# A change to a kernel

A Trainium2 kernel in raw Bass. Each change is traced through the code before it is run; then its result is given, and at the end why.

## The inputs

From the reference program:

~~~python
D_MODEL = 2048
BATCH = 1
SEQ = 512
DEPTH = 1
DEC_BATCH = 8
DEC_SEQ = 1
PAST_LEN = 256
PAGE_SIZE = 128
HEAD_DIM = 128
N_HEADS = D_MODEL // 256
N_KV = N_HEADS // 4
GQA_R = N_HEADS // N_KV
D_NSA = N_HEADS * HEAD_DIM
D_GM = D_MODEL // 2
SGU_GROUPS = D_GM // 128
SGU_GW = D_GM // SGU_GROUPS
CHUNK = 128
CMP_LEN = 32
CMP_STRIDE = 16
SEL_LEN = 64
N_SEL = 16
WINDOW = 512
N_BUCKETS = 32
MAX_DIST = 128
D_FF = 4 * D_MODEL
QBLOCK = 128
EPS = 1e-6
NEG = -1e30
FORCE = 1e6
N_IN = 2 * D_GM + D_NSA + 3 * 2 * N_KV * HEAD_DIM + 3 * N_HEADS + 2 * D_MODEL
kernel_name = 'hybrid_gmlp_nsa_decode_step'
_drawn_inputs = setup_inputs
def setup_inputs(seed: int = 0) -> dict:
    key = jax.random.key(seed)
    ks = jax.random.split(key, 32)
    n_pages = PAST_LEN // PAGE_SIZE
    n_pool = (5 * DEC_BATCH * n_pages) // 4
    win_buf = min(WINDOW, PAST_LEN)
    nrm = lambda k, shape, scale: jax.random.normal(k, shape, jnp.float32) * scale
    gain = lambda k, shape: 1.0 + 0.02 * jax.random.normal(k, shape, jnp.float32)
    page_table = jax.random.permutation(ks[0], n_pool)[:DEC_BATCH * n_pages]
    page_table = page_table.reshape(DEC_BATCH, n_pages).astype(jnp.int32)
    return {
        'x_prompt': nrm(ks[1], (BATCH, SEQ, D_MODEL), 1.0),
        'x_sample': nrm(ks[2], (DEC_BATCH, DEC_SEQ, D_MODEL), 1.0),
        'cache_cmp_kv': nrm(ks[3], (DEPTH, n_pool, PAGE_SIZE, 2, N_KV, HEAD_DIM), 1.0),
        'cache_sel_kv': nrm(ks[4], (DEPTH, n_pool, PAGE_SIZE, 2, N_KV, HEAD_DIM), 1.0),
        'state_win_kv': nrm(ks[5], (DEPTH, DEC_BATCH, win_buf, 2, N_KV, HEAD_DIM), 1.0),
        'page_table': page_table,
        'rel_bias': nrm(ks[6], (N_BUCKETS, N_HEADS), 0.5),
        'g_mix_norm': gain(ks[7], (DEPTH, D_MODEL)),
        'w_in': nrm(ks[8], (DEPTH, D_MODEL, N_IN), D_MODEL ** -0.5),
        'g_sgu': gain(ks[9], (DEPTH, D_GM)),
        'w_sgu': nrm(ks[10], (DEPTH, SGU_GROUPS, CHUNK, CHUNK), 0.5 * CHUNK ** -0.5),
        'b_sgu': 1.0 + nrm(ks[11], (DEPTH, SGU_GROUPS, CHUNK), 0.1),
        'g_q': gain(ks[12], (DEPTH, HEAD_DIM)),
        'g_k': gain(ks[13], (DEPTH, 3, HEAD_DIM)),
        'pos_cmp_k': nrm(ks[14], (DEPTH, CMP_LEN, HEAD_DIM), 0.1),
        'w_cmp_k': nrm(ks[15], (DEPTH, CMP_LEN, HEAD_DIM, HEAD_DIM), (CMP_LEN * HEAD_DIM) ** -0.5),
        'pos_cmp_v': nrm(ks[16], (DEPTH, CMP_LEN, HEAD_DIM), 0.1),
        'w_cmp_v': nrm(ks[17], (DEPTH, CMP_LEN, HEAD_DIM, HEAD_DIM), (CMP_LEN * HEAD_DIM) ** -0.5),
        'w_proj_gmlp': nrm(ks[18], (DEPTH, D_GM, D_MODEL), D_GM ** -0.5),
        'w_proj_nsa': nrm(ks[19], (DEPTH, D_NSA, D_MODEL), D_NSA ** -0.5),
        'w_out': nrm(ks[20], (DEPTH, D_MODEL, D_MODEL), D_MODEL ** -0.5),
        'g_mlp_norm': gain(ks[21], (DEPTH, D_MODEL)),
        'w_up': nrm(ks[22], (DEPTH, D_MODEL, D_FF), D_MODEL ** -0.5),
        'w_down': nrm(ks[23], (DEPTH, D_FF, D_MODEL), D_FF ** -0.5),
    }
def setup_inputs(seed=0):
    import zlib
    import numpy as np
    out = dict(_drawn_inputs(seed))
    spreads = {}
    factors = {'g_mix_norm': 2.73,
     'g_sgu': 2.832,
     'g_q': 8.0,
     'g_k': 8.0,
     'pos_cmp_k': 8.0,
     'g_mlp_norm': 3.158}
    for name, (base, spread) in spreads.items():
        noise = np.random.default_rng([zlib.crc32(name.encode()), seed]).standard_normal(out[name].shape)
        drawn = base * np.exp(spread * noise) if base else spread * noise
        out[name] = jnp.asarray(drawn.astype(out[name].dtype))
    for name, factor in factors.items():
        out[name] = (out[name] * factor).astype(out[name].dtype)
    return out
~~~

## The kernel

This version passes the check below. Parts that the changes do not touch are left out, as marked.

~~~python
from contextlib import ExitStack, contextmanager
import numpy as np
import concourse.bass as bass
from concourse import mybir
F32 = mybir.dt.float32
F32R = mybir.dt.float32r
I32 = mybir.dt.int32
ALU = mybir.AluOpType
ACT = mybir.ActivationFunctionType
P = 128
D_MODEL, SEQ, DEC, PAST, PAGE = 2048, 512, 8, 256, 128
HD, NH, NKV, REP = 128, 8, 2, 4
# ... lines 13 to 15 left out
EPS = 1e-6
NEG = -1e30
NB = 32
TOK = SEQ + DEC
HT = TOK // 2
KT = D_MODEL // P
CH = 4
CK = KT // CH
CW = CK * P
MB = D_MODEL // P
NCH = SEQ // P
NPG = PAST // PAGE
U_CMP, U_KV, U_Q, U_VU, U_GATE = 0, 4, 12, 20, 36
U_PROJ = U_GATE + 2 * MB
U_OUT = U_PROJ + MB
U_FF = U_OUT + MB
UNITS = U_FF
G_FF = 4 * P
NG = D_FF // G_FF
KP = KT // 2
BW = KP * P
NP = 7
A_HALF = NP * HT
BLOCKS = 2 * NP + MB // 2
READS = 6 + MB
B11, T4, B21, B22, T1, T3, T2 = range(NP)
TIMES = (B11, B21, T2, T1, T3, B22, T4)
BANKS = ((0, 2, 0, 1, 0, 1, 0), (4, 2, 4, 5, 4, 5, 4))
# ... lines 44 to 50 stand in the diff
FIRST_W = {0: 0, 1: 2, 3: 1, 4: 3}
L_ALL = SEQ + DEC * PAST
W_ALL = L_ALL // STRIDE
KVT_W = L_ALL + CMP_LEN
W_PROMPT = (SEQ - CMP_LEN) // STRIDE + 1
W_SAMPLE = (PAST - CMP_LEN) // STRIDE + 1
W_USED = W_ALL
CJ = 8
NREL = 640
N_GATE = 3 * NH
X_SEL, X_WIN = 32, 64
X_ROWS = X_WIN + 1
def seen(i):
    return (P * (i + 1) - CMP_LEN) // STRIDE + 1
class Steps:
    def __init__(self, eng, sem):
        self.eng, self.sem, self.n, self.local = eng, sem, 0, 0
    def did(self, ins):
        ins.then_inc(self.sem, 1)
        self.local += 1
        self.n = self.n + 1
        self.eng.wait_ge(self.sem, self.n)
    @contextmanager
    def loop(self, first, last, per):
        with self.eng.Fori(first, last) as i:
            before, start = self.local, self.n
            self.n = start + (i - first) * per
            yield i
# ... lines 79 to 81 left out
def build(nc, t):
    with ExitStack() as ctx:
# ... lines 84 to 100 left out
        w_hi = new("w_hi", [P, CH, CW], F32R)
        w_lo = new("w_lo", [P, CH, CW], F32R)
# ... lines 103 to 117 left out
        g_mlp = gains[:, 16:32]
# ... lines 119 to 191 left out
        at_t = at("at_t", [P, KP, 2 * A_HALF], f2, F32R)
        x_home = at("x_home", [P, KP - 1, 2 * A_HALF], f2)
        x_back = at("x_back", [P, MB + 1, TOK], f2)
        o1 = f2 + 4 * (KP - 1) * 2 * A_HALF
# ... lines 196 to 198 left out
        acc_x = at("acc_x", [P, TOK], o2)
        x2_14 = at("x2_14", [P, TOK], o2 + 4 * TOK)
        x2_15 = at("x2_15", [P, TOK], f2 - 8 * TOK - 32)
        x_sq = at("x_sq", [P, TOK], f2 - 4 * TOK - 32)
        ops = at("ops", [P, NP, HT], f1)
        y_acc = at("y_acc", [P, MB, TOK], o1 + 8 * A_HALF)
        o3 = o1 + 8 * A_HALF + 4 * MB * TOK
        ops_15 = at("ops_15", [P, NP, HT], o3)
# ... lines 207 to 216 left out
        assert o4 == f2 - 8 * TOK - 32 and o4 + 12 * HT + 32 <= f2
        p1_c = at("p1_c", [P, HT], o4)
        p5_c = at("p5_c", [P, HT], o4 + 4 * HT + 16)
        u2_c = at("u2_c", [P, HT], o4 + 8 * HT + 32)
# ... lines 221 to 223 left out
        aux = nc.alloc_psum_tensor("aux", [P, 4, 512], F32)
# ... lines 225 to 233 left out
        chunk_done = sem("chunk_done")
        mm_read = sem("mm_read")
# ... lines 236 to 249 left out
        norm_base = sem("norm_base")
        norm_guess = sem("norm_guess")
        z_made = mm_read
# ... lines 253 to 295 left out
        x2_squared = sem("x2_squared")
        at_src, at_hi, at_ready = sem("at_src"), sem("at_hi"), sem("at_ready")
# ... lines 298 to 304 left out
        ff_copied, ff_read = sem("ff_copied"), sem("ff_read")
# ... lines 306 to 308 left out
        def carry(eng):
            if eng is nc.vector:
# ... lines 311 to 321 left out
        def pair(v):
            return mm[:, 2 * v:2 * v + 2, 0:HT]
        def halves(ap):
            return ap.rearrange("p (a b) -> p a b", a=2)
        def bank(n):
            return (mm if n < 4 else aux)[:, n % 4, 0:HT]
        def down_banks(u):
            n = DOWN_BANKS[u % 4]
            return (mm if n < 4 else aux)[:, n % 4:n % 4 + 2, 0:HT]
        def ring_hi(i):
            n = HI_RING[i]
# ... lines 333 to 337 left out
        def source(i):
            if i >= 2 * NP:
                return w_raw[:, DOWN_SLOT[(i - 2 * NP) % 4], :]
            b = i % NP
            return w_sum[:, :] if b in (2, 5) else w_raw[:, (0, 1, None, 2, 0, None, 3)[b], :]
        def x2_of(j, p):
            if type(j) is int and j == KP - 1:
                return (x2_14, x2_15)[p][:, :]
# ... lines 346 to 348 left out
        N_NORM_K, N_NORM_C, N_NORM_V, N_NORM_X2 = 1, 9, 14, 15
# ... lines 350 to 353 left out
        def _(sp_):
# ... lines 355 to 365 left out
            with sp_.Fori(2, UNITS // 2) as i:
# ... lines 367 to 372 left out
            for n in range(4):
                sp_.wait_ge(lo_split, 4 * (UNITS - 2) + 2 * n + 2)
                load(t["w_ff"][n], n)
            def loads(g, ahead):
                o = BLOCKS * g
                for r in range(2):
                    for s, n in ((ff_sum, 1), (ff_lo, 2), (ff_lo, 0), (ff_lo, 3)):
                        sp_.wait_ge(s, 8 * g + 4 * r + 4 if s is ff_sum else o + NP * r + {2: 4, 0: 5, 3: 7}[n])
                        load(t["w_ff"][16 * g + 4 + (n if r == 0 else 4 + DOWN_SLOT.index(n))], n)
                for k in range(8 if ahead else 4):
                    n = DOWN_SLOT[k % 4]
                    sp_.wait_ge(ff_lo, o + 2 * NP + k + 1)
# ... lines 385 to 393 left out
        def _(pe):
            def unit(u, ah, al, ready, need, hooks=(), before=None, projections=False,
# ... lines 396 to 399 left out
                for c in range(CH):
                    pe.wait_ge(lo_split, 4 * n + c + 1)
                    pe.wait_ge(ready, need(c))
                    if projections:
                        v = c // 2
                        if c % 2 == 0:
                            pe.wait_ge(mm_read, 2 * n - U_PROJ - 1 + v)
                    else:
                        v = u[1]
                        if c == 0 and type(n) is int and n < 4:
                            pe.wait_ge(first_read, n - 1)
                        elif c == 0:
                            pe.wait_ge(mm_read, before(u) if before else n - 1)
                    first = c % 2 == 0 if projections else c == 0
                    final = c % 2 == 1 if projections else c == CH - 1
                    for k in range(CK):
                        kt = CK * c + k
                        wh, wl = w_hi[:, c, k * P:(k + 1) * P], w_lo[:, c, k * P:(k + 1) * P]
                        for w, a, part in ((wh, ah, 0), (wh, al, 1), (wl, ah, 2)):
                            for h in range(2):
                                last = pe.matmul(mm[:, 2 * v + h, 0:HT], w, a[:, kt, h * HT:(h + 1) * HT],
                                                 start=first and k == 0 and part == 0,
                                                 stop=final and k == CK - 1 and part == 2)
                    last.then_inc(chunk_done, 1)
                    if c < len(hooks) and hooks[c]:
                        hooks[c]()
            def norm_sum(n, src=None, made=None):
                src = sq if src is None else src
                pe.wait_ge(*(made or (squared, n)))
                pe.wait_ge(norm_base, n)
                for h in range(2):
                    last = pe.matmul(aux[:, h, 0:HT], ones[:, :], src[:, h * HT:(h + 1) * HT],
                                     start=True, stop=True)
                last.then_inc(summed, 1)
# ... lines 434 to 460 left out
            def x_sum():
                pe.wait_ge(x_added, 1)
                for h in range(2):
                    last = pe.matmul(aux[:, h, 0:HT], ones[:, :], x_two[:, 0, h * HT:(h + 1) * HT],
                                     start=True, stop=True)
                last.then_inc(summed, 1)
            def first_units():
# ... lines 468 to 470 left out
                for n in range(2 * CH):
                    c, u = n // 2, n % 2
                    pe.wait_ge(lo_split, n + 1)
                    for k in range(CK):
# ... lines 475 to 477 left out
                        wh, wl = w_hi[:, n % CH, k * P:(k + 1) * P], w_lo[:, n % CH, k * P:(k + 1) * P]
                        for w, a, part in ((wh, a_hi, 0), (wh, a_lo, 1), (wl, a_hi, 2)):
                            for h in range(2):
                                last = pe.matmul(mm[:, 2 * u + h, 0:HT], w, a[:, kt, h * HT:(h + 1) * HT],
                                                 start=kt == 0 and part == 0, stop=kt == KT - 1 and part == 2)
                    last.then_inc(chunk_done, 1)
# ... lines 484 to 487 left out
            for j in range(4):
                unit(straight(U_KV + 2 * j), a_hi, a_lo, a_ready, x_need,
                     [None, turn_v(j - 1) if j else None, turn_pages(2 * j)])
                unit(straight(U_KV + 2 * j + 1), a_hi, a_lo, a_ready, x_need,
                     [None, lambda: norm_sum(N_NORM_K + j), turn_pages(2 * j + 1)])
# ... lines 493 to 510 left out
            def gate_sums():
# ... lines 512 to 514 left out
                for kt in range(KT):
                    for part, a in enumerate((a_hi, a_lo)):
                        for h in range(2):
                            last = pe.matmul(aux[0:2 * N_GATE, 2 + h, 0:HT], wg_parts[:, kt, :],
                                             a[:, kt, h * HT:(h + 1) * HT],
# ... lines 520 to 538 left out
            for h in range(NH):
                unit(straight(U_Q + h), a_hi, a_lo, a_ready, x_need,
                     [None, turn_v(3) if h == 0 else (lambda: norm_sum(n_norm_q(h - 1))),
# ... lines 542 to 582 left out
            def smp_turn_probs(b):
                def go():
                    pe.wait_ge(smp_probs, b + 1)
                    i8 = ident[0:NH, 0:NH]
                    for br in range(2):
                        for k in range(NPG):
                            dst, src = aux[:, 0, (2 * br + k) * NH:(2 * br + k + 1) * NH], sp[:, br, k * P:(k + 1) * P]
                            if br == 0 and k == 0:
                                pe.matmul(dst, src, i8, start=True, stop=True)
                            else:
                                pe.transpose(dst, src, i8)
# ... lines 594 to 612 left out
            smp_pair(0, [lambda: norm_sum(n_norm_q(NH - 1)), turn_windows,
# ... lines 614 to 617 left out
            norm_sum(N_NORM_V, acc_v, (v_acc, GRP))
# ... lines 619 to 670 left out
                with pe.Fori(REP * g, REP * (g + 1)) as h:
                    for i in range(NCH):
                        u = (U_GATE // 2 + 2 * h + i // 2, i % 2)
                        unit(u, a_hi, a_lo, a_ready, x_need,
                             [None, (None, None, turn_group(h), mix_group(h))[i],
                              turn_probs(g, h, i), attend(g, h, i)], first_hook=scores(g, h, i))
            with pe.Fori(0, MB // 2) as i:
                for p in range(2):
                    unit((U_PROJ // 2 + i, p), a_hi, a_lo, a_ready, lambda c: KT + CK * (c + 1),
                         projections=True)
            late = lambda u: num(u) + MB - 1
            with pe.Fori(0, MB // 2) as i:
                for p in range(2):
                    unit((U_OUT // 2 + i, p), b_hi, b_lo, b_ready, x_need, before=late)
            def product(g, i, js=range(KP)):
                r, b = divmod(i, NP)
                for j in js:
                    wh = ring_hi(i)[:, j // 4, (j % 4) * P:(j % 4 + 1) * P]
                    wl = ring_lo(i)[:, j // 4, (j % 4) * P:(j % 4 + 1) * P]
                    o = TIMES[b] * HT
                    for w, e, part in ((wh, o, 0), (wh, A_HALF + o, 1), (wl, o, 2)):
                        last = pe.matmul(bank(BANKS[r][b]), w, at_t[:, j, e:e + HT],
                                         start=FRESH[b] and j == 0 and part == 0, stop=j == KP - 1 and part == 2,
                                         skip_group_check=not FRESH[b])
                if KP - 1 in js:
                    last.then_inc(ff_used, 1)
            def up_rest(g, r):
# ... lines 698 to 705 stand in the diff
                        pe.wait_ge(ff_read, READS * g + 3 * r + 2)
                    product(g, i)
            def up_pair(g, r):
                pe.wait_ge(ff_lo, BLOCKS * g + NP * r + 1)
                if type(g) is int and g == 0:
                    pe.wait_ge(norm_base, N_NORM_X2 + 1)
                else:
                    pe.wait_ge(ff_read, READS * g - 1 + r)
                product(g, NP * r)
                pe.wait_ge(ff_lo, BLOCKS * g + NP * r + 2)
                if r == 1:
                    pe.wait_ge(ff_read, READS * g + 1)
                product(g, NP * r + 1)
                up_rest(g, r)
            def up_first():
                pe.wait_ge(ff_lo, 1)
                pe.wait_ge(at_ready, KP - 1)
                pe.wait_ge(mm_read, U_OUT + MB + MB - 1)
# ... lines 724 to 734 stand in the diff
                i = 2 * NP + u // 2
                for kt in kts:
                    if u < 2:
                        pe.wait_ge(fb_ready, 4 * g + kt + 1)
                    wh, wl = (x(i)[:, u % 2, kt * P:(kt + 1) * P] for x in (ring_hi, ring_lo))
                    for w, a, part in ((wh, fb_hi, 0), (wh, fb_lo, 1), (wl, fb_hi, 2)):
                        for h in range(2):
                            last = pe.matmul(bank(o + h), w, a[:, kt, h * HT:(h + 1) * HT],
                                             start=kt == 0 and part == 0, stop=kt == 3 and part == 2)
                if 3 in kts:
                    last.then_inc(ff_used if u % 2 else ff_out, 1)
            def down_group(g):
                pe.wait_ge(ff_lo, BLOCKS * g + 2 * NP + 1)
                down_part(g, 0, (0, 1))
                pe.wait_ge(ff_read, READS * g + 4)
                down_part(g, 1, (0, 1))
                for kt in (2, 3):
                    for u in range(2):
                        down_part(g, u, (kt,))
                for u in range(2, MB):
                    if u % 2 == 0:
                        pe.wait_ge(ff_lo, BLOCKS * g + 2 * NP + u // 2 + 1)
                    if u < 4:
                        pe.wait_ge(ff_copied, 8 * g + 4 * (u - 1))
                    pe.wait_ge(ff_read, READS * g + {2: 3, 3: 6}.get(u, 3 + u))
                    down_part(g, u, range(4))
            up_first()
# ... lines 762 to 768 left out
        def _(act):
            steps = Steps(act, act_step)
            run = act.activation
            def hi(u, c):
# ... lines 773 to 775 left out
                if not (type(n) is int and n == 0):
                    act.wait_ge(chunk_done, 4 * n - 3 + c)
                run(w_hi[:, c, :], raw(u, c), ACT.Copy).then_inc(hi_split, 1)
            def beside(u, jobs=(), first=None):
                if first:
                    first()
                for c in range(CH):
# ... lines 783 to 785 left out
            def guess(n, w=TOK):
                act.wait_ge(norm_base, n + 1)
                steps.did(run(nr[:, 0:w], na[:, 0:w], ACT.Ln))
                steps.did(run(nr[:, 0:w], nr[:, 0:w], ACT.Exp, scale=-0.5))
                run(nq[:, 0:w], nr[:, 0:w], ACT.Square).then_inc(norm_guess, 1)
            act.dma_start(gains[:, 0:44], t["gains"]).then_inc(gains_loaded, 16)
            act.wait_ge(cell_set, 1)
            run(small[:, 172:173], small[:, 173:174], ACT.Copy)
            act.wait_ge(gains_loaded, 16)
            def first_hi(n):
# ... lines 796 to 798 left out
                if n >= CH:
                    act.wait_ge(chunk_done, n - CH + 1)
                run(w_hi[:, n % CH, :], raw((0, u), c), ACT.Copy).then_inc(hi_split, 1)
            def x_hi(kt):
# ... lines 803 to 805 left out
                run(a_hi[:, kt, :], x_raw[:, kt, :], ACT.Copy, scale=g_mix[:, kt:kt + 1]).then_inc(act_hi, 1)
# ... lines 807 to 812 left out
            def x_square(kt):
                run(x_two[:, kt, :], x_raw[:, kt, :], ACT.Square).then_inc(x_squared, 1)
            x_chunk(0)
            for c in range(1, CH):
# ... lines 817 to 819 left out
            for kt in range(2 * CH - 2, KT):
# ... lines 821 to 824 left out
            def square(n, u, src):
                act.wait_ge(z_made, num(u) + 1)
                act.wait_ge(summed, n)
                run(sq[:, :], src, ACT.Square).then_inc(squared, 1)
            def v_rows(j):
                act.wait_ge(v_turned, j + 1)
                run(v_row[:, j, :, :], aux[:, 2, :].rearrange("p (k d) -> p k d", k=NCH), ACT.Copy
# ... lines 832 to 844 left out
            def wg_hi():
                act.wait_ge(wg_loaded, 16)
                run(wg_parts[:, :, 0:N_GATE], wg_raw[:, :, :], ACT.Copy).then_inc(wg_hi_made, 1)
            def gates_tanh():
                act.wait_ge(gz_made, 1)
                run(gz[:, :, :], gz[:, :, :], ACT.Tanh, scale=0.5).then_inc(gz_tanh, 1)
            def square_windows():
                act.wait_ge(kc_made, 1)
                act.wait_ge(summed, N_NORM_C)
                run(sq[:, 0:NKV * W_USED], kc_t[:, :, :].rearrange("p g w -> p (g w)"), ACT.Square
# ... lines 855 to 864 left out
            def smp_exps(b):
                act.wait_ge(smp_max, b + 1)
                for n, w in enumerate((PAST + 1, PAST + 1, W_SAMPLE)):
                    last = run(sp[:, n, 0:w], sp[:, n, 0:w], ACT.Exp, bias=mn[0:NH, n:n + 1],
                               accum_out=ls[0:NH, GATE_OF[n]:GATE_OF[n] + 1])
                last.then_inc(smp_exp, 1)
            def smp_ks_in(b):
                act.wait_ge(smp_kturned, 2 * b + 1)
                run(ks_t[:, :, 0:PAST], aux[:, 0, :].rearrange("p (g k) -> p g k", g=NKV), ACT.Copy,
                    scale=g_k[:, 1:2]).then_inc(smp_ks, 1)
            def gelu(b, p, dst):
                act.wait_ge(z_made, U_VU + 2 * b + p + 1)
                run(dst[:, b, :], z[:, p, :], ACT.Gelu_apprx_tanh).then_inc(z_read, 1)
# ... lines 878 to 880 left out
            def copy_queries(h):
                act.wait_ge(scored, NCH * h)
                run(q_h[:, :], q_t[:, h, 0:SEQ], ACT.Copy).then_inc(q_copied, 1)
# ... lines 884 to 896 left out
            def exps(a, i):
                act.wait_ge(s_max, a + 1)
                for n, (x, w) in enumerate(((p_s, P * (i + 1)), (p_w, P * (i + 1)), (p_c, seen(i)))):
                    last = run(x[:, 0:w], x[:, 0:w], ACT.Exp, bias=mn[:, n:n + 1],
                               accum_out=ls[:, GATE_OF[n]:GATE_OF[n] + 1])
                last.then_inc(s_exp, 1)
            def probs_out(a, i):
                act.wait_ge(p_turned, a + 1)
                run(pt_sel[:, 0:i + 1, :], aux[:, 0, 0:P * (i + 1)].rearrange("p (k q) -> p k q", k=i + 1),
                    ACT.Copy).then_inc(pt_sel_made, 1)
            def copy_values(h):
                act.wait_ge(v_normed, 1)
                act.wait_ge(aux3_read, 6 * h)
                run(v_g[:, :], v_t[:, h, :], ACT.Copy).then_inc(v_copied, 1)
            def mixed(kt):
                act.wait_ge(chunk_done, CH * (U_PROJ - 1) + kt // CK + 1)
                src = u_t[:, kt, :] if kt < GRP else q_t[:, kt - GRP, :]
                run(a_hi[:, kt, :], src, ACT.Copy).then_inc(act_hi, 1)
# ... lines 915 to 917 left out
            def head(h, ahead, extra=None):
                for i in range(NCH):
# ... lines 920 to 930 left out
                    run(z[:, i % 2, :], z[:, i % 2, :], ACT.Tanh, scale=0.5).then_inc(g_tanh, 1)
# ... lines 932 to 938 left out
            for c in range(1, CH):
                mixed_chunk(c)
            def split_hi(count, dst, src, func=ACT.Copy):
                act.wait_ge(act_src, count)
                run(dst, src, func).then_inc(act_hi, 1)
            with act.Fori(0, MB // 2) as i:
                for p in range(2):
                    beside((U_PROJ // 2 + i, p))
                    split_hi(1 + 2 * i + p, b_hi[:, 2 * i + p, :], cm[:, :])
            def operands_hi(j):
                act.wait_ge(at_src, 5 * j + 5)
                for p in range(2):
                    act.wait_ge(x2_stored[p], 16 * j + 16)
                act.wait_ge(x2_squared, 2 * j + 2)
                run(at_t[:, j, 0:A_HALF], ops[:, :, :].rearrange("p a b -> p (a b)"), ACT.Copy).then_inc(at_hi, 1)
            def ff_hi_in(g, i, free=None):
                b = i % NP
                if i >= 2 * NP:
                    k = i - 2 * NP
                    act.wait_ge(ff_loaded[DOWN_SLOT[k % 4]], 16 * (4 * g + 3 + k // 4))
                elif b in (0, 1, 6):
                    act.wait_ge(ff_loaded[(0, 1, 3)[min(b, 2)]], 16 * (4 * g + 1 + i // NP))
                else:
                    act.wait_ge(ff_sum, 8 * g + 4 * (i // NP) + {2: 2, 3: 3, 4: 1, 5: 4}[b])
                act.wait_ge(*(free or (ff_used, BLOCKS * g + HI_LAST[i] + 1)))
                run(ring_hi(i), fold(source(i)), ACT.Copy).then_inc(ff_hi, 1)
            for p in range(2):
                beside((U_OUT // 2, p))
            with act.Fori(1, MB // 2 - 1) as i:
                beside((U_OUT // 2 + i, 0), [None, None, lambda: operands_hi(i - 1)])
# ... lines 969 to 982 stand in the diff
                if r == 1 and n < 2:
                    act.wait_ge(ff_read, READS * g + (1, 3)[n])
                dst = (p1_c[:, :], u2_c[:, :], p5_c[:, :], c_out[r][1][:, 0:HT])[n]
                run(dst, bank(BANKS[r][(0, 0, 3, 0)[n]]), ACT.Copy).then_inc(ff_copied, 1)
            def hidden_hi(g, n):
                act.wait_ge(ff_h, 4 * g + n + 1)
                run(fb_hi[:, n, :], c_out[n // 2][n % 2][:, :], ACT.Copy).then_inc(ff_bhi, 1)
            def x2_guess():
                act.wait_ge(norm_base, N_NORM_X2 + 1)
                steps.did(run(y_acc[:, 1, :], y_acc[:, 0, :], ACT.Ln))
                steps.did(run(y_acc[:, 1, :], y_acc[:, 1, :], ACT.Exp, scale=-0.5))
                run(y_acc[:, 2, :], y_acc[:, 1, :], ACT.Square).then_inc(norm_guess, 1)
            def ff_group(g, ahead):
                first = type(g) is int and g == 0
                for n in range(BLOCKS):
                    if n == 2 * NP:
                        copy(g, 1, 3)
                        hidden_hi(g, 3)
                    elif n == NP:
                        copy(g, 0, 3)
                    elif n % NP in (1, 3, 4) and n < 2 * NP:
                        copy(g, n // NP, {1: 0, 3: 1, 4: 2}[n % NP])
                    if n < BLOCKS - 2:
                        if not (first and n == 0):
                            ff_hi_in(g, n + 2)
                    elif ahead:
                        ff_hi_in(g + 1, n + 2 - BLOCKS)
                    if first and n == 5:
# ... lines 1011 to 1016 stand in the diff
            with act.Fori(1, NG - 1) as g:
                ff_group(g, True)
            ff_group(NG - 1, False)
            for p in range(2):
                act.wait_ge(z_stored[p], 16 * (U_Q // 2))
        @block.vector
        def _(dve):
            steps = Steps(dve, dve_step)
            def lo(u, c):
                n = num(u)
                dve.wait_ge(hi_split, 4 * n + c + 1)
                dve.tensor_tensor(w_lo[:, c, :], raw(u, c), w_hi[:, c, :].bitcast(F32), ALU.subtract
                                  ).then_inc(lo_split, 1)
            def beside(u, jobs=(), first=None):
                if first:
                    first()
                for c in range(CH):
                    lo(after(u), c)
                    if c < len(jobs) and jobs[c]:
                        jobs[c]()
            def mean(n, count, w=None):
                dve.wait_ge(summed, n + 1)
                dst, src = (halves(na[:, :]), aux[:, 0:2, 0:HT]) if w is None else (na[:, 0:w], aux[:, 0, 0:w])
                dve.tensor_scalar(dst, src, 1.0 / count, EPS, ALU.mult, ALU.add).then_inc(norm_base, 1)
            def newton(n, dst, w=TOK):
                dve.wait_ge(norm_guess, n + 1)
                steps.did(dve.scalar_tensor_tensor(nq[:, 0:w], nq[:, 0:w], -0.5, na[:, 0:w], ALU.mult, ALU.mult))
                steps.did(dve.scalar_tensor_tensor(dst, nq[:, 0:w], 1.5, nr[:, 0:w], ALU.add, ALU.mult))
            def scale_out(u, dst):
                dve.wait_ge(chunk_done, CH * num(u) + CH)
                dve.tensor_tensor(halves(dst), pair(u[1]), halves(rstd[:, :]), ALU.mult).then_inc(mm_read, 1)
# ... lines 1048 to 1055 left out
            def first_lo(n):
                dve.wait_ge(hi_split, n + 1)
                dve.tensor_tensor(w_lo[:, n % CH, :], raw((0, n % 2), n // 2), w_hi[:, n % CH, :].bitcast(F32),
                                  ALU.subtract).then_inc(lo_split, 1)
            def x_lo(kt):
                dve.wait_ge(act_hi, kt + 1)
                dve.scalar_tensor_tensor(a_lo[:, kt, :], x_raw[:, kt, :], g_mix[:, kt:kt + 1],
                                         a_hi[:, kt, :].bitcast(F32), ALU.mult, ALU.subtract).then_inc(a_ready, 1)
            for c in range(CH):
# ... lines 1065 to 1077 left out
            def first_copy(u):
                dve.wait_ge(chunk_done, 2 * CH - 1 + u)
                dve.tensor_copy(halves(z[:, u, :]), pair(u)).then_inc(first_read, 1)
            def first_scale(u):
                dve.wait_ge(first_read, u + 1)
                dve.tensor_tensor(z[:, u, :], z[:, u, :], rstd[:, :], ALU.mult).then_inc(mm_read, 1)
# ... lines 1084 to 1115 left out
            for j in range(4):
# ... lines 1117 to 1124 left out
                dve.wait_ge(mm_read, n + 2)
                dve.tensor_copy(v_new[:, j, :], z[:, 1, SEQ:TOK])
            def wg_lo():
                dve.wait_ge(wg_hi_made, 1)
                dve.tensor_tensor(wg_parts[:, :, N_GATE:2 * N_GATE], wg_raw[:, :, :],
                                  wg_parts[:, :, 0:N_GATE].bitcast(F32), ALU.subtract).then_inc(wg_split, 1)
            def compressed(kv, dst, made):
# ... lines 1132 to 1134 left out
                dve.tensor_scalar(dst[:, :, :], src[:, :, 0:W_USED], vs_tmp[:, kv:kv + 1], None, ALU.add
                                  ).then_inc(made, 1)
            def gates_in():
                dve.wait_ge(gates_summed, 1)
                dve.tensor_tensor(halves(g_t[:, :]), aux[0:2 * N_GATE, 2:4, 0:HT],
                                  halves(rstd[0:2 * N_GATE, :]), ALU.mult).then_inc(g_t_made, 1)
# ... lines 1141 to 1208 left out
            def smp_keys_in(b):
# ... lines 1210 to 1212 left out
                for br, dst in enumerate((ks_t, kw_t)):
                    dve.tensor_copy(dst[:, :, PAST:PAST + 1], k_t[:, 2 * br:2 * br + 2, bass.ds(SEQ + b, 1)])
# ... lines 1215 to 1231 left out
            def smp_divide(b):
# ... lines 1233 to 1236 left out
                for n, cut, dst in ((0, slice(0, PAST), None), (1, slice(0, PAST), None), (2, slice(0, W_SAMPLE), None),
                                    (0, slice(PAST, PAST + 1), X_SEL), (1, slice(PAST, PAST + 1), X_WIN)):
                    out = sp[:, n, cut] if dst is None else sp[:, 2, dst:dst + 1]
# ... lines 1240 to 1333 left out
            def mixed_chunk(c):
                for kt in range(CK * c, CK * (c + 1)):
                    src = u_t[:, kt, :] if kt < GRP else q_t[:, kt - GRP, :]
                    dve.wait_ge(act_hi, KT + kt + 1)
                    dve.tensor_tensor(a_lo[:, kt, :], src, a_hi[:, kt, :].bitcast(F32), ALU.subtract
                                      ).then_inc(a_ready, 1)
            def head(h, extra=()):
                for i in range(NCH):
                    a = NCH * h + i
                    u = (U_GATE // 2 + 2 * h + i // 2, i % 2)
                    more_jobs = extra[i] if i < len(extra) else [None] * CH
                    jobs = [[lambda: divide(h, a, i)], [lambda: group(h, i)] if i >= 2 else [],
                            [lambda: probs_out(a, i)], []]
                    for c in range(CH):
# ... lines 1348 to 1355 left out
            dve.wait_ge(gates_made, 1)
            dve.wait_ge(pads_set, 1)
            head(0, [[None, None, v_norm, lambda: v_scaled(1, 2)],
                     [lambda: v_scaled(2, 3), lambda: v_scaled(3, 5), lambda: v_scaled(5, 6), v_norm_end],
                     [None, None, None, smp_gating]])
            with steps.loop(1, REP, 16) as h:
                head(h)
            with steps.loop(REP, NH - 1, 16) as h:
                head(h)
            head(NH - 1, [[None] * CH] * 3 + [[lambda: mixed_chunk(0), None, None, None]])
            dve.wait_ge(aux3_read, 6 * NH)
            for c in range(1, CH):
                mixed_chunk(c)
            with dve.Fori(0, MB // 2) as i:
                for p in range(2):
                    m = 2 * i + p
                    u = (U_PROJ // 2 + i, p)
                    n = num(u)
                    def first():
                        dve.wait_ge(g_loaded[p], 16 * i + 16)
                        dve.tensor_tensor(halves(ca[:, :]), pair(0), halves(g_in[:, p, 0, :]), ALU.mult
                                          ).then_inc(mm_read, 1)
                    beside(u, [None, first])
                    dve.wait_ge(chunk_done, CH * n + CH)
                    dve.tensor_tensor(halves(cb[:, :]), pair(1), halves(g_in[:, p, 1, :]), ALU.mult).then_inc(mm_read, 1)
                    dve.wait_ge(mm_read, 2 * n - U_PROJ + 2)
                    dve.tensor_tensor(cm[:, :], ca[:, :], cb[:, :], ALU.add).then_inc(act_src, 1)
                    dve.wait_ge(act_src, m + 1)
# ... lines 1384 to 1404 stand in the diff
                                  at_t[:, j, 0:A_HALF].bitcast(F32), ALU.subtract).then_inc(at_ready, 1)
            def x2_sum(i, p):
                u = (U_OUT // 2 + i, p)
                dve.wait_ge(x_in_loaded[p], 16 * i + 16)
                dve.wait_ge(chunk_done, CH * num(u) + CH)
                dve.tensor_tensor(halves(x2_of(i, p)), pair(p), halves(x2_of(i, p)), ALU.add).then_inc(mm_read, 1)
            for p in range(2):
                beside((U_OUT // 2, p))
                x2_sum(0, p)
            with dve.Fori(1, MB // 2 - 1) as i:
                beside((U_OUT // 2 + i, 0), [lambda: operands_in(i - 1), None, None, lambda: operands_lo(i - 1)])
                x2_sum(i, 0)
                beside((U_OUT // 2 + i, 1))
                x2_sum(i, 1)
            beside((U_OUT // 2 + MB // 2 - 1, 0), [lambda: operands_in(KP - 2), None, None, lambda: operands_lo(KP - 2)])
            x2_sum(MB // 2 - 1, 0)
            def ff_lo_in(g, i, made=None):
                dve.wait_ge(ff_hi, made or BLOCKS * g + i + 1)
                if not (type(g) is int and g == 0 and i < 2):
                    dve.wait_ge(ff_used, BLOCKS * g + i - 1)
                dve.tensor_tensor(ring_lo(i), fold(source(i)), ring_hi(i).bitcast(F32), ALU.subtract).then_inc(ff_lo, 1)
            def w_sums(g, r, n):
                n_raw = 16 * (4 * g + 1 + r)
                a11, a12, a21, a22 = (w_raw[:, s, :] for s in range(4))
                if n == 0:
                    dve.wait_ge(ff_loaded[2], n_raw)
                    dve.tensor_tensor(a11, a11, a21, ALU.subtract).then_inc(ff_sum, 1)
                if n == 1:
                    dve.wait_ge(ff_loaded[3], n_raw)
                    dve.wait_ge(ff_sum, 8 * g + 4 * r + 1)
                    dve.tensor_tensor(w_sum[:, :], a22, a11, ALU.subtract).then_inc(ff_sum, 1)
                if n == 2:
                    dve.tensor_tensor(a21, a21, a22, ALU.add).then_inc(ff_sum, 1)
                if n == 3:
                    dve.wait_ge(ff_sum, 8 * g + 4 * r + 2)
                    dve.tensor_tensor(w_sum[:, :], a12, w_sum[:, :], ALU.subtract).then_inc(ff_sum, 1)
            def c_in(g, r, n):
                dst = (c_out[r][0][:, 0:HT], c_out[r][1][:, HT:TOK], c_out[r][0][:, HT:TOK])[n]
                dve.wait_ge(ff_used, BLOCKS * g + NP * r + (2, 5, 6)[n])
                dve.wait_ge(ff_copied, 8 * g + 4 * r + (1, 3, 2)[n])
                dve.tensor_tensor(dst, bank(BANKS[r][(1, 4, 5)[n]]), (p1_c, p5_c, u2_c)[n][:, :], ALU.add
# ... lines 1446 to 1452 left out
            def hidden_lo(g, n):
                dve.wait_ge(ff_bhi, 4 * g + n + 1)
                dve.tensor_tensor(fb_lo[:, n, :], c_out[n // 2][n % 2][:, :], fb_hi[:, n, :].bitcast(F32), ALU.subtract
                                  ).then_inc(fb_ready, 1)
            def y_in(g, u, first=False):
                dve.wait_ge(ff_used if u % 2 else ff_out,
                            BLOCKS * g + 2 * NP + u // 2 + 1 if u % 2 else MB // 2 * g + u // 2 + 1)
                y = halves(y_acc[:, u, :])
                if first:
                    if u == 0:
                        dve.wait_ge(r_stored, 16)
                    dve.tensor_copy(y, down_banks(u)).then_inc(ff_read, 1)
                else:
                    dve.tensor_tensor(y, down_banks(u), y, ALU.add).then_inc(ff_read, 1)
            def y_out(u):
                y = y_acc[:, u, :]
                dve.wait_ge(ff_read, READS * (NG - 1) + 6 + u + 1)
                if u == 0:
                    dve.wait_ge(r_back, 16)
                steps.did(dve.tensor_tensor(y, y, x_back[:, MB, :], ALU.mult))
                if u % 2 == 0:
                    dve.wait_ge(x2_back[u // 2], 16)
                dve.tensor_tensor(y, y, x_back[:, u, :], ALU.add).then_inc(y_done, 1)
            def x2_base():
                dve.wait_ge(summed, N_NORM_X2 + 1)
                dve.tensor_scalar(halves(y_acc[:, 0, :]), aux[:, 0:2, 0:HT], 1.0 / D_MODEL, EPS, ALU.mult, ALU.add
                                  ).then_inc(norm_base, 1)
            def x2_scale():
                base, r, q, r2 = (y_acc[:, n, :] for n in range(4))
                dve.wait_ge(norm_guess, N_NORM_X2 + 1)
                steps.did(dve.scalar_tensor_tensor(q, q, -0.5, base, ALU.mult, ALU.mult))
                steps.did(dve.scalar_tensor_tensor(r, q, 1.5, r, ALU.add, ALU.mult))
                dve.tensor_tensor(r2, r, r, ALU.mult).then_inc(r_made, 1)
            def first_pair():
                ff_lo_in(0, 0)
# ... lines 1488 to 1508 stand in the diff
                if first:
                    first_pair()
                else:
                    ff_lo_in(g, i + 1)
                    w_sums(g, r, 1)
                    if r == 0:
                        y_in(g - 1, MB - 1, type(g) is int and g == 1)
                    else:
                        hidden(g, 0)
                    ff_lo_in(g, i + 2)
                    w_sums(g, r, 2)
                ff_lo_in(g, i + 3)
                w_sums(g, r, 3)
                c_in(g, r, 0)
                ff_lo_in(g, i + 4)
                if first:
                    x2_base()
                if r == 1:
                    hidden(g, 1)
                    hidden_lo(g, 0)
                ff_lo_in(g, i + 5)
                if r == 1:
                    hidden_lo(g, 1)
                ff_lo_in(g, i + 6)
                c_in(g, r, 1)
                ff_lo_in(g, i + 7)
                if r == 0:
# ... lines 1536 to 1541 left out
            def ff_group(g, final=False):
                first = type(g) is int and g == 0
# ... lines 1544 to 1548 left out
                for k in range(MB // 2):
                    if k < MB // 2 - 1:
                        ff_lo_in(g, 2 * NP + k + 1)
                    elif not final:
                        ff_lo_in(g + 1, 0)
# ... lines 1554 to 1567 left out
        def _(pool):
# ... lines 1569 to 1674 left out
            with pool.Fori(0, MB // 2) as i:
                for p in range(2):
                    pool.wait_ge(mm_read, U_PROJ + 2 * (2 * i + p) - 2)
                    pool.dma_start(g_in[:, p, :, :], merge_d.rearrange("(m t) p n -> m p t n", t=2)[2 * i + p]
                                   ).then_inc(g_loaded[p], 16)
            pool.wait_ge(mm_read, U_OUT + MB)
            pool.wait_ge(b_ready, MB)
            steps.did(pool.memset(acc_x[:, :], 0.0))
            def x_in(i, p):
                pool.dma_start(x2_of(i, p), t["x_t"][2 * i + p]).then_inc(x_in_loaded[p], 16)
            def x2_spill(i, p):
                m = 2 * i + p
                pool.wait_ge(mm_read, U_OUT + MB + m + 1)
                if not (type(i) is int and i == 0):
                    pool.wait_ge(x2_stored[p], 16 * i)
                pool.dma_start(x2_d[m], x2_of(i, p)).then_inc(x2_stored[p], 16)
                if not (type(i) is int and i == MB // 2 - 1):
                    x_in(i + 1, p)
                if not (type(m) is int and m == 0):
                    pool.wait_ge(x2_squared, m)
                carry(nc.gpsimd)
                steps.did(pool.tensor_tensor(x_sq[:, :], x2_of(i, p), x2_of(i, p), ALU.mult))
                pool.tensor_tensor(acc_x[:, :], acc_x[:, :], x_sq[:, :], ALU.add).then_inc(x2_squared, 1)
# ... lines 1698 to 1712 left out
            pool.wait_ge(ff_used, BLOCKS * (NG - 1) + 2 * NP)
# ... lines 1714 to 1720 left out
def _layout(a):
# ... lines 1722 to 1740 left out
    w_up = up.reshape(KP, 2, P, D_FF // P // 2, 2, P).transpose(3, 4, 1, 2, 0, 5).reshape(NG, 8, P, BW)
# ... lines 1742 to 1791 left out
~~~

## The check

Each version is built for the chip and then run in the instruction-level simulator with its race detector on. The run must end, and the outputs must be finite and agree with the reference within bounds. A version can fail by a data race, a semaphore race, a deadlock, NaN or inf, wrong values, a read of memory that it has not written, or a refusal by the build. The simulator fills memory that was never written with NaN and refuses most reads of bytes that still belong to an earlier tile.

## Change 1, to the kernel above

~~~diff
--- before.py
+++ after.py
@@ -44,7 +44,7 @@
 FRESH = (True, True, False, True, False, False, False)
 DOWN_BANKS = (6, 2, 0, 4)
 DOWN_SLOT = (1, 2, 0, 3)
-HI_RING = (0, 1, 2) * 6 + (1, 0, 1, 2)
+HI_RING = (0, 2, 1) * 6 + (2, 0, 2, 1)
 HI_LAST = tuple(max([e for e in range(i) if HI_RING[e] == HI_RING[i]]
                     or [e - BLOCKS for e in range(BLOCKS) if HI_RING[e] == HI_RING[i]]) for i in range(BLOCKS))
 X_PIECES = ((0, 1), (1, CK), (CK, 2 * CK), (2 * CK, 3 * CK), (3 * CK, KT))
@@ -698,8 +698,8 @@
                 for b in range(2, NP):
                     i = NP * r + b
                     pe.wait_ge(ff_lo, BLOCKS * g + i + 1)
-                    if b == 2 and r == 0 and type(g) is int and g == 0:
-                        pe.wait_ge(at_ready, KP + 1)
+                    if b in (2, 3) and r == 0 and type(g) is int and g == 0:
+                        pe.wait_ge(at_ready, KP + b - 1)
                     if b in (2, 4, 5):
                         pe.wait_ge(ff_copied, 8 * g + 4 * r + {2: 1, 4: 2, 5: 3}[b])
                     if b == 6:
@@ -724,11 +724,11 @@
                 product(0, 0, range(KP - 1))
                 pe.wait_ge(ff_lo, 2)
                 pe.wait_ge(mm_read, U_OUT + MB + MB)
-                product(0, 1, range(KP - 1))
-                norm_sum(N_NORM_X2, acc_x, (x2_squared, MB))
+                product(0, 1, range(KP - 2))
                 pe.wait_ge(at_ready, KP)
                 product(0, 0, [KP - 1])
-                product(0, 1, [KP - 1])
+                norm_sum(N_NORM_X2, acc_x, (x2_squared, MB))
+                product(0, 1, [KP - 2, KP - 1])
                 up_rest(0, 0)
             def down_part(g, u, kts):
                 o = DOWN_BANKS[u % 4]
@@ -969,14 +969,20 @@
                 beside((U_OUT // 2 + i, 1))
             beside((U_OUT // 2 + MB // 2 - 1, 0), [None, None, lambda: operands_hi(KP - 2)])
             ff_hi_in(0, 0, (chunk_done, CH * (UNITS - 1) + 2))
-            ff_hi_in(0, 2, (at_ready, KP - 1))
-            ff_hi_in(0, 1, (chunk_done, CH * UNITS))
+            ff_hi_in(0, 1, (at_ready, KP - 1))
+            act.wait_ge(mm_read, U_OUT + 2 * MB - 1)
+            act.wait_ge(chunk_done, CH * UNITS)
+            run(ops_15[:, 0:2, :], halves(x2_14[:, :]), ACT.Copy, scale=g_mlp[:, 2 * KP - 2:2 * KP - 1]
+                ).then_inc(at_src, 1)
             act.wait_ge(at_src, 5 * KP - 3)
             run(at_t[:, KP - 1, 0:4 * HT].rearrange("p (a b) -> p a b", b=HT)[:, 0:4:2, :], ops_15[:, 0:4:2, :], ACT.Copy
                 ).then_inc(at_hi, 1)
+            ff_hi_in(0, 2, (chunk_done, CH * UNITS))
+            act.wait_ge(at_src, 5 * KP - 1)
+            run(at_t[:, KP - 1, T2 * HT:A_HALF], ops_15[:, T2, :], ACT.Copy).then_inc(at_hi, 1)
             act.wait_ge(at_src, 5 * KP)
             run(at_t[:, KP - 1, HT:2 * HT], ops_15[:, 1, :], ACT.Copy)
-            run(at_t[:, KP - 1, 3 * HT:A_HALF], ops_15[:, 3:NP, :].rearrange("p a b -> p (a b)"), ACT.Copy
+            run(at_t[:, KP - 1, 3 * HT:T2 * HT], ops_15[:, 3:T2, :].rearrange("p a b -> p (a b)"), ACT.Copy
                 ).then_inc(at_hi, 1)
             def copy(g, r, n):
                 act.wait_ge(ff_used, BLOCKS * g + NP * r + (1, 3, 4, 7)[n])
@@ -1011,6 +1017,7 @@
                         x2_guess()
                     if n in (NP, NP + 3, NP + 6):
                         hidden_hi(g, (n - NP) // 3)
+            act.wait_ge(x2_squared, MB)
             for p in range(2):
                 act.wait_ge(x2_stored[p], 16 * (MB // 2))
             ff_group(0, True)
@@ -1384,21 +1391,24 @@
                     dve.wait_ge(act_hi, 2 * KT + m + 1)
                     dve.tensor_tensor(b_lo[:, m, :], cm[:, :], b_hi[:, m, :].bitcast(F32), ALU.subtract
                                       ).then_inc(b_ready, 1)
-            def scale(j, p, n, dst):
+            def scale(j, p, dst):
                 dve.wait_ge(mm_read, U_OUT + MB + 2 * j + p + 1)
                 dve.tensor_scalar(dst[:, 2 * p:2 * p + 2, :], halves(x2_of(j, p)), g_mlp[:, bass.ds(2 * j + p, 1)], None,
                                   ALU.mult).then_inc(at_src, 1)
-            def operands(j, dst):
-                dve.wait_ge(at_src, 5 * j + 2)
-                dve.tensor_tensor(dst[:, T1:T1 + 2, :], dst[:, 1:4:2, :], dst[:, 0:2, :], ALU.subtract).then_inc(at_src, 1)
-                dve.wait_ge(at_src, 5 * j + 3)
-                dve.tensor_tensor(dst[:, T2, :], dst[:, B22, :], dst[:, T1, :], ALU.subtract).then_inc(at_src, 1)
-                dve.wait_ge(at_src, 5 * j + 4)
-                dve.tensor_tensor(dst[:, T4, :], dst[:, B21, :], dst[:, T2, :], ALU.subtract).then_inc(at_src, 1)
+            def operands(j, dst, n):
+                dve.wait_ge(at_src, 5 * j + 1 + n)
+                if n == 1:
+                    dve.tensor_tensor(dst[:, T1:T1 + 2, :], dst[:, 1:4:2, :], dst[:, 0:2, :], ALU.subtract
+                                      ).then_inc(at_src, 1)
+                elif n == 2:
+                    dve.tensor_tensor(dst[:, T2, :], dst[:, B22, :], dst[:, T1, :], ALU.subtract).then_inc(at_src, 1)
+                else:
+                    dve.tensor_tensor(dst[:, T4, :], dst[:, B21, :], dst[:, T2, :], ALU.subtract).then_inc(at_src, 1)
             def operands_in(j):
-                scale(j, 0, 0, ops)
-                scale(j, 1, 1, ops)
-                operands(j, ops)
+                for p in range(2):
+                    scale(j, p, ops)
+                for n in range(1, 4):
+                    operands(j, ops, n)
             def operands_lo(j):
                 dve.wait_ge(at_hi, j + 1)
                 dve.tensor_tensor(at_t[:, j, A_HALF:2 * A_HALF], ops[:, :, :].rearrange("p a b -> p (a b)"),
@@ -1488,21 +1498,25 @@
                 for n in range(3):
                     w_sums(0, 0, n)
                 x2_sum(MB // 2 - 1, 1)
-                scale(KP - 1, 1, 0, ops_15)
-                ff_lo_in(0, 1, 3)
-                scale(KP - 1, 0, 1, ops_15)
+                scale(KP - 1, 1, ops_15)
+                ff_lo_in(0, 1)
+                operands(KP - 1, ops_15, 1)
                 dve.wait_ge(at_hi, KP)
                 cut = lambda o: at_t[:, KP - 1, o:o + 4 * HT].rearrange("p (a b) -> p a b", b=HT)[:, 0:4:2, :]
                 dve.tensor_tensor(cut(A_HALF), ops_15[:, 0:4:2, :], cut(0).bitcast(F32), ALU.subtract
                                   ).then_inc(at_ready, 1)
-                operands(KP - 1, ops_15)
+                operands(KP - 1, ops_15, 2)
+                operands(KP - 1, ops_15, 3)
+                dve.wait_ge(at_hi, KP + 1)
+                dve.tensor_tensor(at_t[:, KP - 1, A_HALF + T2 * HT:2 * A_HALF], ops_15[:, T2, :],
+                                  at_t[:, KP - 1, T2 * HT:A_HALF].bitcast(F32), ALU.subtract).then_inc(at_ready, 1)
                 ff_lo_in(0, 2)
-                dve.wait_ge(at_hi, KP + 1)
+                dve.wait_ge(at_hi, KP + 2)
                 dve.tensor_tensor(at_t[:, KP - 1, A_HALF + HT:A_HALF + 2 * HT], ops_15[:, 1, :],
                                   at_t[:, KP - 1, HT:2 * HT].bitcast(F32), ALU.subtract)
-                dve.tensor_tensor(at_t[:, KP - 1, A_HALF + 3 * HT:2 * A_HALF],
-                                  ops_15[:, 3:NP, :].rearrange("p a b -> p (a b)"),
-                                  at_t[:, KP - 1, 3 * HT:A_HALF].bitcast(F32), ALU.subtract).then_inc(at_ready, 1)
+                dve.tensor_tensor(at_t[:, KP - 1, A_HALF + 3 * HT:A_HALF + T2 * HT],
+                                  ops_15[:, 3:T2, :].rearrange("p a b -> p (a b)"),
+                                  at_t[:, KP - 1, 3 * HT:T2 * HT].bitcast(F32), ALU.subtract).then_inc(at_ready, 1)
             def ff_pair(g, r):
                 first = type(g) is int and g == 0 and r == 0
                 i = NP * r
~~~

### Trace

1. Hunks in order.
 - `HI_RING`: slot labels 1 and 2 exchanged; `HI_LAST` follows.
 - `up_rest`: b=2 waits `at_ready` KP+1, b=3 waits KP+2.
 - `up_first`: `norm_sum` (aux banks 4, 5; `acc_x`) moves after `product(0, 0, [KP - 1])`; product 1 leaves j=6 and 7 for last.
 - ACT prologue: block 1 is split before block 2; ACT makes the p=0 scale into `ops_15[:, 0:2, :]`; the T2 copy becomes its own `at_hi` step.
 - ACT before `ff_group(0, True)`: new wait `x2_squared` MB.
 - `scale`/`operands`: signatures changed, operands issued by n.
 - `first_pair`: DVE order changed; one more `at_ready`.

2. Ring. Is the permutation whole? Length 18+4=22=BLOCKS. Slots are now 0:0, 1:2, 2:1, ..., 16:2, 17:1, 18:2, 19:0, 20:2, 21:1. `HI_LAST`: i=3→0, 4→1, 5→2, 18→16, 19→15, 20→18, 21→17, and 0, 1, 2 → 19-22, 20-22, 21-22. The old tuple gives the same list, since only names moved. The mapping of n to buffers is partly left out, but the gates moved with the slots: slot 2 still opens at `(at_ready, KP - 1)`, now for block 1, and slot 1 at `(chunk_done, CH * UNITS)`, now for block 2. Every first write keeps its gate.

3. `ff_hi` counts. ACT now issues blocks 0, 1, 2, so `ff_lo_in(0, 1)` with its default 2 means blocks 0 and 1, and `ff_lo_in(0, 2)` with 3 means all three. Formerly block 1 came third, hence the explicit 3. Does the lo slot of block 1 lose its guard, since block 1's hi no longer waits for `chunk_done` CH*UNITS? `ff_lo_in(0, 1)` follows `x2_sum(MB // 2 - 1, 1)` on DVE, which waits `chunk_done` CH*(U_OUT+15)+CH = CH*UNITS. That line closes it. Sources: block 1 reads w_raw slot 1 under `ff_loaded[1]`; block 2 reads `w_sum` under `ff_sum` 2, made by `w_sums` before `x2_sum`.

4. The ACT scale. Its input `x2_14` is `x2_of(7, 0)`, written by x2_sum with `mm_read` U_OUT+MB+14+1 = U_OUT+2*MB-1, the value ACT waits for. Column 2*KP-2=14 of `g_mlp` matches 2j+p. Shapes are [P,2,HT] on both sides; slots 0:2 are those of p=0. An ACTIVATE takes a [P,1] scale operand. Can `ops_15` still be in use by the last unit? The former writer came after x2_sum(7,1), so after CH*UNITS; ACT waits `chunk_done` CH*UNITS itself. Good.

5. `at_src` with two incrementing engines: can a wait be met by the wrong one? After j=0..6 it stands at 35. DVE adds scale p=1 and ACT adds p=0, unordered, giving 37. Waits are: operands n=1 at 35+1+1=37, ACT at 5*KP-3=37, operands n=2 at 38, n=3 at 39, ACT at 39 and 40. None asks for 36. The increments 38, 39, 40 come from DVE behind the wait for 37. Could ACT's addition meet an older wait? ACT waited for 35 in `operands_hi(KP - 2)` first, and DVE's last older wait, 34, precedes increment 35. DVE's next addition follows `at_hi` 7 in `operands_lo(KP - 2)`, hence ACT's wait for 35. No ambiguity remains.

6. Operand slots: B11=0, T4=1, B21=2, B22=3, T1=4, T3=5, T2=6. n=1 reads slots 0, 1, 3 and writes 4, 5; n=2 writes 6 from 3 and 4; n=3 overwrites slot 1 from 2 and 6, after n=1 has completed (at_src 39). ACT's first copy reads 0 and 2, which nobody rewrites. Its second reads 6 after 39. Its third reads 1 and 3:6 after 40. Widths: T2*HT:A_HALF is HT; 3*HT:T2*HT is 3*HT. All seven hi slots are written once. The uncounted slot-1 copy precedes the counted one, and the Trainium skill's ScalarE queue is strict FIFO, with DVE waiting on the later instruction.

7. Lo halves. DVE waits `at_hi` 8 for slots 0, 2; 9 for slot 6; 10 for slots 1, 3..5. `at_ready` runs 7, 8, 9, 10. PE: products 0 and 1 use B11, B21 at 8; b=2 uses T2 at 9; b=3 uses T1 at 10, and T3, B22, T4 follow in order. Each TIMES entry is ready.

8. Is there a cycle? DVE `ff_lo_in(0, 2)` needs `ff_hi` 3 and `ff_used` 1. `ff_used` 1 comes from `product(0, 0, [7])`, gated by `at_ready` 8, which DVE gave earlier, and `ff_lo` 2, also earlier. ACT's block 2 needs `ff_sum` 2 and the old units done. ACT's wait for 39 needs operands n=2, behind `at_hi` 8 which ACT gave before. ACT's 40 needs n=3, placed before DVE's wait for `at_hi` 9. PE's `norm_sum` waits `x2_squared` 16 from Pool, whose printed waits are on mm_read and its own stores. No circle.

9. Product split: block 0 in bank 0, block 1 in bank 2, starts at j=0, stops at j=7; `ff_used` increments once each because only the last call holds KP-1. j=6 falls in the second call, so all eight are taken. `norm_sum` writes banks 4, 5, outside both groups. Group 0's later r=1 blocks on bank 4 still wait `norm_base` N_NORM_X2+1.

10. The moved `norm_sum` removes a guard. `copy(0, 0, 0)` needs `ff_used` 1, which formerly lay behind `x2_squared` MB. `p1_c` starts at o4 = f2-8*TOK-32, exactly `x2_15`, and `p5_c`, `u2_c` run into `x_sq`; Pool reads and writes those until its sixteenth square. Could ACT write there too soon? `act.wait_ge(x2_squared, MB)` now stands before `ff_group(0, True)`, with the `x2_stored` waits beside it. DVE's read of `x2_15` lies behind at_src 40. Closed. `acc_x` is read later: `c_in(0, 0, 0)` waits `ff_used` 2, after norm_sum, since MATMULs complete in program order, and `x2_base` waits `summed`. The address o2 is left out; the printed early ACT writes go to p1_c and ring slots, not to names at o2.

11. Callers: `operands_in` passes three arguments to `scale` and three to `operands`, five increments per j as before. No printed wait still relies on KP+1 being final; Pool's left-out lines cannot be checked.

12. Weighing: the riskiest access is ACT's early write to `p1_c` over `x2_15`, closed by the new `x2_squared` wait; next is the shared `at_src`, closed by every wait lying at 37 or above. No fault was found; the forecast is a pass.

Verdict before the run: it passes the check (chance of passing: 87 in 100).

### Result

The version passed the check. It also gave the right result on a Trainium2 chip.

## Why change 1 passed

A near version failed with a data race:

~~~text
RaceCondition: Single-core race (core 0)
WRITE(c_00_123) without proper synchronization with prior op READ(acc_x_114) which is PE instruction #10692, but this WRITE is only synchronized with PE instructions through #10691.
Prior Instruction I-5231 :  PE Matmult wait:S[norm_base]>=15 out=[dt.float32@aux_set:[[2048, 128], [1, 260]]] in=[dt.float32@acc_x_114_set:[[520, 128], [1, 260]], dt.float32@ones_52_set:[[128, 128], [1, 128]]] start_tensor_calc=True stop_tensor_calc=True tile_size=(128, 128) tile_position=(0, 0) 
[cut]
~~~

From that version to this one:

~~~diff
--- before.py
+++ after.py
@@ -728,6 +728,6 @@
                 pe.wait_ge(at_ready, KP)
                 product(0, 0, [KP - 1])
+                norm_sum(N_NORM_X2, acc_x, (x2_squared, MB))
                 product(0, 1, [KP - 2, KP - 1])
-                norm_sum(N_NORM_X2, acc_x, (x2_squared, MB))
                 up_rest(0, 0)
             def down_part(g, u, kts):
~~~

The easiest place to break was the place of `norm_sum(N_NORM_X2, acc_x, (x2_squared, MB))` in `up_first`. It reads `acc_x`, and the group's first output is likely stored over those bytes. If the writer is `c_in(0, 0, 0)`, its own printed waits are `ff_used` at 2 and `ff_copied` at 1.

`ff_used` reaches 2 on the last matmul of block 1's product. This version issues `norm_sum` just before `product(0, 1, [KP - 2, KP - 1])`. The Trainium skill's TensorE page states that matmuls start and complete in program order, so `ff_used` 2 also covers the reads of `acc_x`.

The near version put `norm_sum` after that product. Its message says that the write of `c_00_123` was ordered only through PE #10691, and that #10692, a matmul reading `acc_x_114` behind `norm_base` >= 15, was not covered. #10691 is likely the product's last matmul, and the writer is likely `c_in(0, 0, 0)` on DVE; the cut message names neither. The address lines are left out, so the overlap comes from the message.

The later `norm_sum` also stops `ff_used` 1 from implying the sixteenth square. The new `act.wait_ge(x2_squared, MB)` restores that order for `p1_c` over `x2_15`.

The trace in hindsight. The forecast was right. Step 10 decided it: it named `acc_x`, `ff_used` 2 and matmul order, the guard that the near run lacks, though it ranked `p1_c` first in step 12. It did not show that `c_00` overlies `acc_x`; the address lines are left out and the message supplies it.

One false step: step 8 says of Pool "printed waits are on mm_read and its own stores"; `b_ready` MB and `x2_squared` m are printed too, and neither makes a cycle.

The recounts of `HI_LAST`, `at_src` 35 to 40, `at_hi` 8 to 10 and `at_ready` 7 to 10 agree. Steps 2 and 11 left the ring buffers and Pool's unseen lines open; the pass settles them for the simulator, and the chip gave the right result.

To carry over. When a PE read is moved past matmuls whose completion count frees a buffer, check that the read still precedes the increment that the overwriting engine waits for, and that every other order the old place implied has its own wait.
